# A change to a kernel

A Trainium2 kernel in raw Bass. Each change is traced through the code before it is run; then its result is given, and at the end why.

## The inputs

From the reference program:

~~~python
D_MODEL = 1024
BATCH = 1
SEQ = 256
DEPTH = 2
N_MEM = 256
D_MIX = D_MODEL
NSA_HEADS = 8
NSA_KV_HEADS = 2
NSA_GROUP = NSA_HEADS // NSA_KV_HEADS
HEAD_DIM = 64
D_NSA = NSA_HEADS * HEAD_DIM
D_KV = NSA_KV_HEADS * HEAD_DIM
ROT_DIM = HEAD_DIM // 4
ROPE_THETA = 500000.0
CMP_BLOCK = 32
CMP_STRIDE = 16
CMP_HIDDEN = 256
SEL_BLOCK = 64
SEL_TOPN = 16
WINDOW = 512
Q_BLOCK = 128
D_CONV = D_MIX // 4
CONV_WIDTH = 31
D_POOL = D_MIX // 4
POOL_WINDOWS = (2, 4, 8, 16)
POOL_GROUP = D_POOL // len(POOL_WINDOWS)
IN_SPLITS = (D_NSA,) + (D_KV,) * 6 + (3 * NSA_HEADS, D_CONV, D_CONV, D_POOL)
IN_OFFSETS = tuple(int(v) for v in np.cumsum(IN_SPLITS)[:-1])
D_IN = sum(IN_SPLITS)
XA_HEADS = 4
XA_HEAD_DIM = D_MODEL // XA_HEADS
PEER_HEADS = 8
PEER_KEYS = 128
PEER_EXPERTS = PEER_KEYS ** 2
PEER_QDIM = 256
PEER_HALF = PEER_QDIM // 2
PEER_TOPK = 16
TOKEN_CHUNK = 128
EPS = 1e-6
NEG = -1e30
FORCE = 1e4
kernel_name = 'hymba_style_nsa_conv_pool_peer_block'
~~~

The reference program's inputs, by name, type and shape:

~~~text
x: float32 [1, 256, 1024]
mem: float32 [1, 256, 1024]
positions: int32 [1, 256]
norm_mix_g: float32 [2, 1024]
w_in: float32 [2, 1024, 2072]
cmp_pe: float32 [2, 2, 32, 64]
cmp_w1: float32 [2, 2, 2048, 256]
cmp_w2: float32 [2, 2, 256, 64]
conv_w: float32 [2, 31, 256]
conv_b: float32 [2, 256]
conv_ln_g: float32 [2, 256]
conv_ln_b: float32 [2, 256]
conv_pw_w: float32 [2, 256, 256]
conv_pw_b: float32 [2, 256]
pool_w: float32 [2, 4, 64, 64]
pool_scale: float32 [2, 256]
w_out: float32 [2, 1024, 1024]
norm_xa_g: float32 [2, 1024]
norm_mem_g: float32 [2, 1024]
xa_wq: float32 [2, 1024, 1024]
xa_wkv: float32 [2, 1024, 2048]
xa_wo: float32 [2, 1024, 1024]
norm_ffn_g: float32 [2, 1024]
peer_wq: float32 [2, 1024, 2048]
peer_subkeys: float32 [2, 2, 128, 128]
peer_u: float32 [2, 16384, 1024]
peer_v: float32 [2, 16384, 1024]
final_g: float32 [1024]
~~~

## The kernel

This version passes the check below. Parts that the changes do not touch are left out, as marked.

~~~python
from contextlib import ExitStack
import math
import numpy as np
import concourse.bass as bass
from concourse import mybir
F32 = mybir.dt.float32
I32 = mybir.dt.int32
U32 = mybir.dt.uint32
ALU = mybir.AluOpType
ACT = mybir.ActivationFunctionType
AX = mybir.AxisListType
P = 128
D = 1024
KC = D // P
TILES = 2
S = TILES * P
# ... lines 17 to 29 left out
PAIRS = PH * TOPK
# ... lines 31 to 35 left out
B = 2
NB = PAIRS // B
QUARTER = NB // 4
AHEAD = 5
ROWS = AHEAD * B
# ... lines 41 to 59 left out
BLOCKS = ["ab", "zq", "zk1", "zk2", "ck", "cv", "wo0", "wo1", "xq0", "xq1", "xo0", "xo1", "pq0", "pq1", "pq2", "pq3"]
MEM_BLOCKS = ["mk0", "mk1", "mv0", "mv1"]
WHERE = {n: i for i, n in enumerate(BLOCKS + MEM_BLOCKS)}
STEP_JOBS = {
    "mem_turn": ["MT0", "MT1", "MT2", "MT3"], "mix_norm": ["NT0", "NT1"], "ab": ["AB"], "zq": ["ZQ"], "zk1": ["ZK1"],
    "zk2": ["ZK2"], "branch_gates": ["GT"], "turn_kv": ["KT", "QT", "PM"], "cmp_hidden": ["HID"],
    "cmp_hidden_turn": ["HT"], "cmp_kv": ["KC"],
# ... lines 67 to 71 left out
    "xa_turn": ["XT0", "XT1"], "xa_out": ["XO0", "XO1"], "xo0": ["XW0"], "xo1": ["XW1"],
    "mem_kv0": ["MK0"], "mem_kv1": ["MK1"], "mem_kv2": ["MK2"], "mem_kv3": ["MK3"],
    "mem_kv4": ["MV0"], "mem_kv5": ["MV1"], "mem_kv6": ["MV2"], "mem_kv7": ["MV3"],
    "ffn_norm": ["NF0", "NF1"], "pq0": ["PQ0"], "pq1": ["PQ1"], "pq2": ["PQ2"], "pq3": ["PQ3"],
    "sub_scores0": ["PK0"], "sub_scores1": ["PK1"], "sub_scores2": ["PK2"], "sub_scores3": ["PK3"],
# ... lines 77 to 79 left out
FIRST_JOBS = {"pq0_later": ["PQL"], "sub_scores0_later": ["PKL"]}
JOB_BLOCKS = {"AB": ["ab"], "ZQ": ["zq"], "ZK1": ["zk1"], "ZK2": ["zk2"], "HID": ["ck", "cv"], "WO0": ["wo0"],
              "WO1": ["wo1"], "XQ0": ["xq0"], "XQ1": ["xq1"], "XW0": ["xo0"], "XW1": ["xo1"], "PQ0": ["pq0"],
              "PQ1": ["pq1"], "PQ2": ["pq2"], "PQ3": ["pq3"], "MK0": ["mk0"], "MK2": ["mk1"], "MV0": ["mv0"],
# ... lines 84 to 90 left out
PLAN = ["mix_norm", "zq", "rank1", "rank_more1", "ab", "rank_pairs1", "rank_pairs_more1", "look_up1",
# ... lines 92 to 98 left out
        "xa_scores", "xa_turn", "xa_out", "xo0", "xo1", "ffn_norm", "pq0", "sub_scores0", "rank0", "rank_more0",
        "pq1", "rank_pairs0", "rank_pairs_more0", "sub_scores1", "look_up0", "look_up_more0", "gates0", "pq2",
        "sub_scores2", "pq3", "sub_scores3"]
MEM_PLAN = ["mix_norm", "zq", "rank1", "rank_more1", "ab", "rank_pairs1", "rank_pairs_more1", "look_up1",
            "look_up_more1", "conv_in", "gates1", "zk1", "rank2", "rank_more2", "rank_pairs2", "rank_pairs_more2",
            "look_up2", "look_up_more2", "zk2", "rope", "rank3", "rank_more3", "turn_kv", "rank_pairs3",
            "rank_pairs_more3", "branch_gates", "gates2", "gates3", "look_up3", "look_up_more3", "cmp_in",
            "cmp_hidden", "cmp_hidden_turn", "conv0", "conv1", "cmp_kv", "conv2", "conv3", "cmp_scores",
            "sel_scores", "sel_more", "sel_exps", "cmp_probs", "conv4", "conv5", "cmp_out", "sel_turn", "win_scores",
            "win_more", "win_exps", "conv6", "conv7", "sel_values0", "sel_values1", "sel_out", "conv_norm",
            "win_turn", "conv_act", "win_values0", "win_values1", "win_out", "small_branches", "mix_turn", "wo0",
            "wo1", "xa_norm", "xq0", "xq1", "xa_scores", "xa_turn", "xa_out", "xo0", "xo1", "mem_kv0", "mem_kv1",
            "mem_kv2", "mem_kv3", "mem_kv4", "mem_kv5", "mem_kv6", "mem_kv7", "ffn_norm", "pq0", "sub_scores0",
            "rank0", "rank_more0", "pq1", "rank_pairs0", "rank_pairs_more0", "sub_scores1", "look_up0",
            "look_up_more0", "gates0", "pq2", "sub_scores2", "pq3", "sub_scores3"]
FIRST_PLAN = ["mix_norm", "rope_tables", "zq", "mem_norm", "rope_sin", "ab", "conv_in", "zk1", "conv0", "conv1",
              "mem_turn", "zk2", "conv2", "conv3", "mem_gain", "mem_kv0", "rope", "turn_kv", "cmp_in",
              "branch_gates", "mem_kv1", "conv4", "conv5", "cmp_hidden", "sel_scores", "sel_more", "cmp_hidden_turn",
              "sel_exps", "mem_kv2", "conv6", "conv7", "cmp_kv", "sel_turn", "conv_norm", "cmp_scores", "win_scores",
# ... lines 118 to 127 stand in the diff
             "rank3", "rank_more3", "rank_pairs3", "rank_pairs_more3", "gates3", "look_up3", "look_up_more3",
             "first_out"]
LENGTH = {"mix_norm": 4, "ab": 4, "zq": 4, "zk1": 4, "zk2": 4, "conv_in": 0, "conv": 2, "rope": 3, "branch_gates": 0,
          "sel_exps": 0, "win_exps": 0, "sel_values": 4, "win_values": 4, "turn_kv": 5, "rank": 3, "rank_more": 2, "rank_pairs": 3, "rank_pairs_more": 3, "look_up": 3, "look_up_more": 3,
          "gates": 2, "first_out": 2, "cmp_in": 6, "cmp_hidden": 6,
          "cmp_hidden_turn": 2, "cmp_kv": 2, "cmp_scores": 4, "sel_scores": 4, "sel_more": 3, "cmp_probs": 3, "cmp_out": 3,
          "sel_turn": 4, "win_scores": 4, "win_more": 3, "sel_out": 2, "conv_norm": 4, "win_turn": 4, "conv_act": 3,
          "win_out": 2, "small_branches": 3, "mix_turn": 2, "wo": 9, "xa_norm": 7, "xq": 8, "xa_scores": 6,
# ... lines 136 to 141 stand in the diff
    for name, length in zip(plan, lengths):
        passed += length
        due = within * passed // sum(lengths)
        vector[name] = due - done
        tensor[name] = max(due - LAG, 0) - max(done - LAG, 0)
        done = due
    scalar = {**vector, "start": 0, plan[0]: vector[plan[0]] + AT_START}
# ... lines 149 to 155 stand in the diff
    TURN_PARTS.append(round((2 * math.pi - sum(TURN_PARTS)) * 2 ** _bits) / 2 ** _bits)
TURN_PARTS.append(2 * math.pi - sum(TURN_PARTS))
ROUNDER = 1.5 * 2 ** 23
SIGNALS = [
    "tile_consts_loaded", "smalls_loaded", "fixed_loaded", "ident_loaded", "mem_loaded", "final_gain_loaded",
    "x_loaded", "x_later_loaded", "out_stored", "mix_gain_loaded", "zq_half_loaded",
    "vector_step", "kv_rope_done", "cmp_in_built", "h_scaled", "cmp_max_taken", "cmp_probs_ready",
    "sel_scored", "win_scored", "o_mixed", "conv_out", "conv_var", "conv_affine", "conv_silu",
    "x_mixed", "x_attended", "norm_var", "norm_rstd", "xs_max", "xs_probs", "experts_ranked", "mem_gained",
    "rope_reduced", "zeroed", "routed",
    "scalar_step", "norm_squares", "norm_std", "x_normed", "z_copied", "gate_exp", "b_exp", "q_turned",
    "k_turned", "v_kept", "pool_kept", "cmp_hidden", "cmp_exp", "cmp_turned", "sel_exp", "sel_turned", "win_exp",
    "win_turned", "pool_mean", "conv_std", "conv_exp", "cat_ready", "xq_ready", "xs_exp", "xs_turned", "xo_ready",
    "pq_ready", "pk_ready", "gate_exps", "mem_turned", "mem_k_ready", "mem_v_ready", "rope_sin",
    "first_routed", "gates_ready", "gates_spread", "h_taken", "dots_done", "slots_free", "mem_g_kept",
    "gelu_done", "diag_done", "mem_g_loaded", "experts_added", "out_ready",
    "final_var", "final_std",
]
def build_program(nc, a):
    with ExitStack() as ctx:
# ... lines 176 to 179 left out
        uv_rows = sb("uv_rows", [P, ROWS, 2, D])
        w_ring = sb("w_ring", [P, RING, KC * BLK])
        zq_kept = sb("zq_kept", [P, KC * BLK // 2])
        mem_k = sb("mem_k", [P, KC, N_MEM])
        mem_v = sb("mem_v", [P, 2, D])
        xs = sb("xs", [P, TILES * D])
        h_t = sb("h_t", [P, KC, P])
# ... lines 187 to 197 left out
        h_scale = sb("h_scale", [P, 1])
# ... lines 199 to 202 left out
        diag = sb("diag", [P, ROWS, HT])
        ident_st = sb("ident_st", [P, HT])
        ident = sb("ident", [P, P])
# ... lines 206 to 208 left out
        fixed = sb("fixed", [P, HEADS + TOPK + HALF + 2 * KC])
# ... lines 210 to 215 left out
        st = sb("st", [P, 96])
# ... lines 217 to 219 left out
        act_b = sb("act_b", [P, AHEAD, B])
        gelu_b = sb("gelu_b", [P, AHEAD, B])
# ... lines 222 to 225 left out
        h_ps = psum("h_ps", [P, D])
# ... lines 227 to 238 left out
        xq_t = area3[:, 0:D].rearrange("p (c t) -> p c t", c=KC)
# ... lines 240 to 246 left out
        cat_t = h_t
        rope_tmp = [area2[:, 1024 + 160 * i:1184 + 160 * i].rearrange("p (h d) -> p h d", h=20) for i in range(4)]
        xo_t = cat_t
        landed = [ctx.enter_context(nc.semaphore(f"rows_landed{j}")) for j in range(ROWS)]
        sems = {n: ctx.enter_context(nc.semaphore(n)) for n in SIGNALS}
# ... lines 252 to 256 left out
        def small(name, lo=0, n=None):
            at, w = SMALL[name]
            return smalls[:, at + lo:at + (w if n is None else lo + n)]
        def tile_const(name, lo=0, n=None):
            at, w = TC[name]
            return tcon[:, at + lo:at + (w if n is None else lo + n)]
        def stage(dense, experts, mem_layer=None, first=False, last=False):
            plan = LAST_PLAN if last else FIRST_PLAN if first else PLAN if mem_layer is None else MEM_PLAN
            turns = {} if first else LAST_TURNS if last else TURNS if mem_layer is None else MEM_TURNS
            if dense is not None:
                layer, tile = dense // TILES, dense % TILES
            own_half = dense is not None and tile == 0
            step_jobs = {**STEP_JOBS, **(TILE0_JOBS if own_half else {}), **(FIRST_JOBS if first else {})}
            jobs = [job for name in plan for job in step_jobs.get(name, ())]
            blocks = [b for job in jobs for b in JOB_BLOCKS.get(job, ())]
            at = {n: i for i, n in enumerate(jobs)}
            places = FIRST_PLACES if first else [i % RING for i in range(len(blocks))]
            place = dict(zip(blocks, places))
            use = {b: places[:i + 1].count(places[i]) for i, b in enumerate(blocks)}
            def held_earlier(name):
                return next((b for b in blocks if place[b] == place[name] and use[b] == use[name] - 1), None)
            last_use = {b: LAST_USE[b] for b in blocks}
            if first:
                last_use["pq0"] = "PQL"
            score_jobs, score_heads, keys, key_chunks = (2, 4, P, 1) if own_half else (4, 2, S, 2)
            loads_smalls = own_half
            etile = experts % TILES if experts is not None else None
            mem_raw, mem_t, mem_g, mem_g_later = (
                uv_rows[:, i, :, :] if i == 0 else uv_rows[:, i, :, :].rearrange("p a (c m) -> p (a c) m", m=N_MEM)
                for i in range(4))
            if not first:
# ... lines 288 to 293 stand in the diff
                return (earlier + k) % ROWS
            def landed_by(k):
                return (served + k) // ROWS * 16 + 16
            def bank_of(job):
                return bank[at[job] % BANKS]
            def wait_filled(eng, job):
                eng.wait_ge(filled[at[job] % BANKS], at[job] // BANKS + 1)
            def wait_drained(eng, job):
                eng.wait_ge(drained[at[job] % BANKS], at[job] // BANKS + 1)
            def drain(ins, job):
                ins.then_inc(drained[at[job] % BANKS], 1)
            def place_rows(name):
                if place[name] < RING:
                    return w_ring[:, place[name], :]
                at_slot = SPARE_SLOT + 2 * (place[name] - RING)
                return uv_rows[:, at_slot:at_slot + 2, :, :].rearrange("p s a n -> p (s a n)")
            def weights(name):
                return place_rows(name).rearrange("p (c n) -> p c n", c=KC)
# ... lines 312 to 328 left out
            def run(eng, name, steps, batch_run):
                b = 0
                for step_name in ["start"] + plan:
                    if step_name in steps:
                        steps[step_name]()
                    n = turns.get(name, {}).get(step_name, 0)
                    if n:
                        batch_run(b, b + n)
                        b += n
                if experts is not None:
                    batch_run(b, NB)
            with nc.Block(no_gpsimd_drain=not last) as block:
                @block.sync
                def _(sp):
# ... lines 343 to 345 left out
                    def block_of(name, lo=0, n=KC * BLK):
                        src_layer = mem_layer if name in MEM_BLOCKS else layer
# ... lines 348 to 360 left out
                    if first:
                        sp.dma_start(xs[:, 0:D], a["x"][:, 0, :]).then_inc(sems["x_loaded"], 16)
                        sp.dma_start(ident[:, :], a["ident"]).then_inc(sems["ident_loaded"], 16)
# ... lines 364 to 374 left out
                    elif loads_smalls:
                        load_kept()
                        load_smalls(0, N_SMALL).then_inc(sems["smalls_loaded"], 16)
                    if dense is not None and not first:
                        load_tile_consts()
                    for i, name in enumerate(blocks):
                        if first and i < 3:
                            continue
                        if mem_layer == 1 and name == "mk0":
# ... lines 384 to 402 left out
                def _(pool):
                    def spread_gate(k, earlier=served):
                        nc.gpsimd.tensor_tensor(diag[:, slot_of(k, earlier), :], ident_st[:, :],
                                                gate[:, k:k + 1].to_broadcast([P, HT]), ALU.mult).then_inc(
                                                    sems["gates_spread"], 1)
# ... lines 408 to 412 left out
                    if first:
                        pool.wait_ge(sems["first_routed"], 1)
                        pool.wait_ge(sems["mem_g_kept"], 16)
                        for k in range(ROWS):
                            if k == 8:
                                pool.wait_ge(sems["first_routed"], 2)
                            for name, job in (("pq1", "PQ1"), ("pq2", "PQ2")):
# ... lines 420 to 423 left out
                        for k in range(ROWS):
                            spread_gate(k)
                        pool.wait_ge(sems["gates_spread"], ROWS)
                    else:
                        for k in range(ROWS, PAIRS):
                            if k % (PAIRS // 4) == 0:
                                pool.wait_ge(sems["gates_ready"], k // (PAIRS // 4))
                            pool.wait_ge(sems["slots_free"], k - ROWS + 1)
                            gather(k)
                            spread_gate(k)
                    if not first and not last:
                        pool.wait_ge(sems["gates_ready"], 4)
                        for k in range(ROWS):
                            pool.wait_ge(sems["slots_free"], PAIRS + k - ROWS + 1)
                            gather(k, served_next)
                            spread_gate(k, served_next)
                        pool.wait_ge(sems["gates_spread"], PAIRS)
                @block.vector
                def _(dve):
# ... lines 443 to 457 stand in the diff
                            for r in range(2):
                                part = xs[r * HT:(r + 1) * HT, etile * D + c * BLK:etile * D + (c + 1) * BLK]
                                v.tensor_tensor(part, part, acc_pe[c * HT:(c + 1) * HT, r * BLK:(r + 1) * BLK],
                                                ALU.add).then_inc(sems["experts_added"], 1)
                        dve.wait_ge(sems["experts_added"], 4)
                    norms = [0]
                    def norm_tail():
                        norms[0] += 1
                        dve.wait_ge(sems["norm_squares"], norms[0])
                        v.tensor_scalar(st[:, 1:2], st[:, 0:1], 1.0 / D, EPS, ALU.mult, ALU.add).then_inc(
                            sems["norm_var"], 1)
                        dve.wait_ge(sems["norm_std"], norms[0])
                        v.reciprocal(st[:, 3:4], st[:, 2:3]).then_inc(sems["norm_rstd"], 1)
                    def gain_rows(jobs2, gain):
                        for i, job in enumerate(jobs2):
                            wait_filled(dve, job)
                            ins = v.tensor_tensor(
                                h_t[:, 4 * i:4 * i + 4, :], bank_of(job)[:, :].rearrange("p (c t) -> p c t", c=4),
# ... lines 476 to 509 left out
                    def start():
                        if experts is not None:
                            experts_start()
                        if first:
# ... lines 514 to 517 left out
                            step.mark(v.tensor_tensor(ident_st[:, :], ident[:, 0:HT], ident[:, HT:P], ALU.add))
                            halves = ident[:, :].rearrange("p (k r i) -> p k r i", k=2, r=2)
# ... lines 520 to 525 left out
                    def mem_gain():
                        dve.wait_ge(sems["mem_turned"], 4)
                        for gained, of in ((mem_g, 0), (mem_g_later, 1)):
                            v.tensor_tensor(gained, mem_t, gain_mem[:, of * KC:(of + 1) * KC].unsqueeze(2).to_broadcast(
                                [P, KC, N_MEM]), ALU.mult).then_inc(sems["mem_gained"], 1)
                    def mix_norm():
# ... lines 532 to 594 left out
                    def cmp_kv():
                        wait_filled(dve, "KC")
                        step.mark(v.tensor_copy(cmp_kt[:, :], bank_of("KC")[:, 0:NC]))
                        ins = v.tensor_tensor(
                            cmp_vb[:, :, :].rearrange("p (k g) d -> p k g d", k=KV_HEADS),
                            bank_of("KC")[:, NC:NC + P].rearrange("p (k d) -> p k d", k=KV_HEADS).unsqueeze(2)
# ... lines 601 to 603 left out
                        drain(ins, "KC")
# ... lines 605 to 702 left out
                    def ffn_norm():
# ... lines 704 to 730 left out
                    def rank_half(groups, part):
                        if part == 1:
                            pass
                        elif groups[0] == 0:
                            dve.wait_ge(sems["pk_ready"], 1)
                        elif first:
# ... lines 737 to 775 left out
                            step(v.tensor_copy(expert_base[:, :], small("first")))
# ... lines 777 to 781 left out
                    def early_pairs():
# ... lines 783 to 792 left out
                        step(v.tensor_copy(expert_base[:, :], small("first")))
# ... lines 794 to 820 left out
                        dve.wait_ge(sems["final_std"], 1)
                        step(v.reciprocal(st[:, 3:4], st[:, 2:3]))
                        v.scalar_tensor_tensor(out=rows, in0=rows, scalar=st[:, 3:4], in1=final_gain,
                                               op0=ALU.mult, op1=ALU.mult).then_inc(sems["out_ready"], 1)
                    taps = [CONV_W * i // 8 for i in range(9)]
                    steps = {
                        "start": start, "rope_tables": rope_tables, "rope_sin": rope_sin, "mem_norm": mem_norm,
                        "mem_gain": mem_gain, "mix_norm": mix_norm, "conv_in": conv_in, "rope": rope, "branch_gates": branch_gates,
                        "cmp_in": cmp_inputs, "cmp_kv": cmp_kv,
                        "sel_scores": lambda: score_pairs("SS", "sel_scored", 0),
                        "sel_more": lambda: score_pairs("SS", "sel_scored", 1),
                        "win_more": lambda: score_pairs("SW", "win_scored", 1), "cmp_scores": cmp_scores,
                        "cmp_probs": cmp_probs, "cmp_out": lambda: branch_out("OC", 0, st[:, 24:32], o_sum),
                        "sel_out": sel_out, "win_scores": win_scores, "win_out": win_out,
                        "conv_norm": conv_norm,
                        "wo0": lambda: add_to_x("WO0", 0, "x_mixed"), "wo1": lambda: add_to_x("WO1", 1, "x_mixed"),
                        "xa_norm": xa_norm, "xa_scores": xa_scores, "xa_turn": xa_probs,
                        "xo0": lambda: add_to_x("XW0", 0, "x_attended"),
# ... lines 839 to 844 stand in the diff
                        steps[f"gates{i}"] = lambda i=i: expert_gates(i)
                        signal = "routed" if i else "first_routed"
                        for part, more in enumerate(("", "_more")):
                            groups, heads = range(4 * i, 4 * i + 4), range(2 * i, 2 * i + 2)
                            if first and i == 0:
                                groups, heads = range(0, 2), range(0, 1)
                            steps[f"rank{more}{i}"] = lambda g=groups, p=part: rank_half(g, p)
                            steps[f"rank_pairs{more}{i}"] = lambda h=heads, p=part: rank_pairs(h, p)
                            steps[f"look_up{more}{i}"] = lambda h=heads, s=signal, p=part: look_up(h, s, p)
                            if first and i == 0:
                                steps[f"rank{more}0_later"] = lambda p=part: rank_half(range(2, 4), p)
                                steps[f"rank_pairs{more}0_later"] = lambda p=part: rank_pairs(range(1, 2), p)
                                steps[f"look_up{more}0_later"] = lambda p=part: look_up(range(1, 2), "first_routed", p)
                    run(dve, "vector", steps, batch_run)
                    if experts is not None:
                        experts_end()
                    if last:
                        dve.wait_ge(sems["norm_squares"], 3)
                        v.scalar_tensor_tensor(out=st[:, 1:2], in0=st[:, 4:5], scalar=D * EPS, in1=st[:, 5:6],
                                               op0=ALU.add, op1=ALU.add).then_inc(sems["final_var"], 1)
                        dve.wait_ge(sems["final_std"], 2)
                        step(v.reciprocal(st[:, 3:4], st[:, 2:3]))
                        for c in range(2):
                            cols = slice(c * BLK, (c + 1) * BLK)
                            rows = xs[:, D + c * BLK:D + (c + 1) * BLK]
                            v.scalar_tensor_tensor(out=rows, in0=rows, scalar=st[:, 3:4], in1=final_gain[:, cols],
                                                   op0=ALU.mult, op1=ALU.mult).then_inc(sems["out_ready"], 1)
                        dve.wait_ge(sems["out_ready"], 3)
                @block.scalar
                def _(act):
# ... lines 875 to 881 stand in the diff
                                    act.wait_ge(sems["dots_done"], k + 1)
                                    s.activation(gelu_b[:, b % AHEAD, at_b], act_b[:, b % AHEAD, at_b],
                                                 ACT.Gelu_apprx_tanh, scale=h_scale[:, 0:1]).then_inc(
                                                     sems["gelu_done"], 1)
                                    act.wait_ge(sems["gelu_done"], b + k % B + 1)
                                    act.wait_ge(sems["gates_spread"], k - ROWS + 1)
# ... lines 888 to 900 stand in the diff
                                                 sems["diag_done"], 1)
                    norms = [0]
                    def norm(src, out, squares):
                        norms[0] += 1
                        s.activation(squares, src, ACT.Square, accum_out=st[:, 0:1]).then_inc(sems["norm_squares"], 1)
                        act.wait_ge(sems["norm_var"], norms[0])
                        s.activation(st[:, 2:3], st[:, 1:2], ACT.Sqrt).then_inc(sems["norm_std"], 1)
                        act.wait_ge(sems["norm_rstd"], norms[0])
                        s.activation(out, src, ACT.Copy, scale=st[:, 3:4]).then_inc(sems["x_normed"], 1)
                    def sqrt_table():
                        if first:
                            act.wait_ge(sems["zeroed"], 1)
                            s.activation(roots[:, 0:1], zero[:, 0:1], ACT.Sqrt)
                    def tile_norm():
                        norm(xs[:, tile * D:(tile + 1) * D], x_n, x_n)
                    def tile_rstd():
                        norms[0] += 1
# ... lines 918 to 946 left out
                    def mem_turn():
# ... lines 948 to 950 left out
                    def mix_norm():
# ... lines 952 to 959 left out
                    def copy_z(i):
                        if i and experts is not None:
# ... lines 962 to 1050 left out
                    def xa_out():
# ... lines 1052 to 1056 left out
                    def ffn_norm():
# ... lines 1058 to 1077 left out
                    steps = {
                        "first_out": first_out,
                        "start": start, "rope_sin": rope_sin, "mem_norm": mem_norm, "mem_turn": mem_turn,
                        "mix_norm": mix_norm, "conv_in": conv_in, "zq": lambda: copy_z(0),
# ... lines 1082 to 1089 left out
                        "win_exps": lambda: exp_heads("win_scored", "win_exp", 48), "win_turn": win_turn,
                        "conv_norm": conv_norm, "conv_act": conv_act, "small_branches": small_branches,
                        "mix_turn": lambda: copy_bank(cat_t[:, 0:4, :], "OT", "cat_ready", view=c_t(4)),
                        "xa_norm": xa_norm, "xa_scores": xa_scores, "xa_turn": xa_turn, "xa_out": xa_out,
                        "ffn_norm": ffn_norm,
                    }
                    for i in range(2):
                        steps[f"xq{i}"] = lambda i=i: copy_bank(xq_t[:, 4 * i:4 * i + 4, :], f"XQ{i}", "xq_ready",
                                                                view=c_t(4))
                    for i in range(8):
                        steps[f"mem_kv{i}"] = lambda i=i: mem_kv(i)
                    for i in range(4):
                        steps[f"pq{i}"] = lambda i=i: queries(f"PQ{i}", 4 * i, 4)
                        steps[f"gates{i}"] = lambda i=i: gate_exps(i)
                        steps[f"sub_scores{i}"] = lambda i=i: sub_scores(f"PK{i}", 4 * i, 4)
                    if first:
                        steps["pq0"] = lambda: queries("PQ0", 0, 2)
# ... lines 1107 to 1112 stand in the diff
                            act.wait_ge(sems["experts_added"], 2 * c + 2)
                            s.activation(junk[:, c * BLK:(c + 1) * BLK], xs[:, D + c * BLK:D + (c + 1) * BLK],
                                         ACT.Square, accum_out=st[:, 4 + c:5 + c]).then_inc(sems["norm_squares"], 1)
                        act.wait_ge(sems["final_var"], 2)
                        s.activation(st[:, 2:3], st[:, 1:2], ACT.Sqrt, scale=1.0 / D).then_inc(sems["final_std"], 1)
                @block.tensor
                def _(pe):
                    def batch_run(b0, b1):
                        for k in range(b0 * B, b1 * B):
# ... lines 1122 to 1128 stand in the diff
                                    mm = pe.matmul(acc_pe[c * HT:(c + 1) * HT, r * BLK:(r + 1) * BLK],
                                                   diag[tok, slot_of(k), :],
                                                   uv_rows[tok, slot_of(k), 1, c * BLK:(c + 1) * BLK], start=(k == 0),
                                                   stop=False, skip_group_check=True)
                            mm.then_inc(sems["slots_free"], 1)
                    def open_job(job):
                        if at[job] >= BANKS:
                            pe.wait_ge(drained[at[job] % BANKS], at[job] // BANKS)
                        return bank_of(job)
                    def close_job(mm, job):
                        mm.then_inc(filled[at[job] % BANKS], 1)
                    def need_weights(name):
                        pe.wait_ge(w_landed[place[name]], 16 * use[name])
                        return weights(name)
                    def turn(job, sources):
                        out = open_job(job)
                        for i, src in enumerate(sources):
                            mm = pe.transpose(out[:, i * P:(i + 1) * P], src, ident[:, :])
# ... lines 1147 to 1157 left out
                    def query_rows():
                        out, later = open_job("ZQ"), weights("zq")
                        kept = zq_kept[:, :].rearrange("p (c n) -> p c n", c=KC // 2)
                        for c in range(KC):
                            if c % 4 == 0:
                                if c:
                                    need_weights("zq")
                                elif own_half:
# ... lines 1166 to 1168 left out
                            w = kept[:, c, :] if c < KC // 2 else later[:, c, :]
                            mm = pe.matmul(out[:, :], h_t[:, c, :], w, start=(c == 0), stop=(c == KC - 1))
                        close_job(mm, "ZQ")
                    def rows_product(job, w, lhs):
                        close_job(product(open_job(job)[:, :], [(lhs[:, c, :], w[:, c, :]) for c in range(KC)]), job)
                    def cols_product(job, w, of=range(4)):
                        out = open_job(job)
                        for o in of:
                            mm = product(out[:, (o - of[0]) * P:(o - of[0] + 1) * P],
                                         [(w[:, c, o * P:(o + 1) * P], h_t[:, c, :]) for c in range(KC)])
                        close_job(mm, job)
                    def mem_turn():
                        for m in range(2):
                            turn_normed([f"MT{2 * m}", f"MT{2 * m + 1}"], mem_raw[:, m, :])
                    def mem_kv(i):
# ... lines 1184 to 1189 left out
                        if i < 4:
                            job = f"MK{i}"
                            out = open_job(job)
                            for n in range(2):
                                o = 2 * k + n
                                mm = product(out[:, n * N_MEM:(n + 1) * N_MEM],
                                             [(w[:, c, o * P:(o + 1) * P], mem_g[:, c, :]) for c in range(KC)])
                        else:
                            job = f"MV{i - 4}"
                            mm = product(open_job(job)[:, :],
                                         [(mem_g[:, c, k * P:(k + 1) * P], w[:, c, :]) for c in range(KC)])
# ... lines 1201 to 1208 left out
                    def keep_warm():
                        pe.wait_ge(sems["ident_loaded"], 16)
                        for _ in range(4):
                            pe.matmul(h_ps[:, 0:P], ident[:, :], ident[:, :], start=True, stop=True)
                    def mix_norm():
# ... lines 1214 to 1219 left out
                    def gate_products():
                        wg = small("wg").rearrange("p (c n) -> p c n", c=KC)
                        if loads_smalls:
                            pe.wait_ge(sems["smalls_loaded"], 16)
                        close_job(product(open_job("GT")[:, 0:24], [(h_t[:, c, :], wg[:, c, :]) for c in range(KC)]),
# ... lines 1225 to 1257 left out
                    def cmp_kv():
                        pe.wait_ge(sems["cmp_hidden"], 1)
                        wait_drained(pe, "HT")
                        out = open_job("KC")
# ... lines 1262 to 1269 left out
                        close_job(mm, "KC")
# ... lines 1271 to 1291 left out
                    def cmp_scores():
                        wait_drained(pe, "KC")
# ... lines 1294 to 1369 left out
                    def xa_out():
# ... lines 1371 to 1373 left out
                        for i in range(2):
                            out = open_job(f"XO{i}")
                            for k in range(4):
                                o = 4 * i + k
                                mm = product(out[:, k * P:(k + 1) * P],
                                             [(mem_v[:, m, o * P:(o + 1) * P], xprobs_t[:, o // 2, m, :])
                                              for m in range(2)])
                            close_job(mm, f"XO{i}")
                    def xo(i):
                        pe.wait_ge(sems["xo_ready"], 2)
                        rows_product(f"XW{i}", need_weights(f"xo{i}"), xo_t)
                    def sub_scores(job, lo, n, copies):
                        subk = small("subk").rearrange("p (e n) -> p e n", e=2)
                        pe.wait_ge(sems["pq_ready"], copies)
                        out = open_job(job)
                        for k in range(n):
                            j = lo + k
# ... lines 1391 to 1402 stand in the diff
                        "zk2": lambda: rows_product("ZK2", need_weights("zk2"), h_t),
                        "branch_gates": gate_products, "turn_kv": turn_kv, "cmp_hidden": cmp_hidden,
                        "cmp_hidden_turn": cmp_hidden_turn,
                        "sel_scores": lambda: scores("SS", 2), "cmp_kv": cmp_kv, "cmp_scores": cmp_scores,
                        "cmp_probs": cmp_probs, "sel_turn": lambda: turn_probs("TS", "sel_exp"), "cmp_out": cmp_out,
                        "win_scores": lambda: scores("SW", 3),
                        "win_turn": lambda: turn_probs("TW", "win_exp"),
                        "conv_norm": conv_norm,
                        "conv_act": conv_act, "small_branches": small_branches, "mix_turn": mix_turn,
                        "xa_norm": lambda: x_turned(["NX0", "NX1"], "x_mixed"), "xa_scores": xa_scores, "xa_turn": xa_turn,
                        "xa_out": xa_out, "ffn_norm": lambda: x_turned(["NF0", "NF1"], "x_attended"),
                    }
                    for i in range(2):
                        steps[f"sel_values{i}"] = lambda i=i: weighted("OS", 0, "sel_turned", i)
                        steps[f"win_values{i}"] = lambda i=i: weighted("OW", 1, "win_turned", i)
                        steps[f"wo{i}"] = lambda i=i: wo(i)
                        steps[f"xq{i}"] = lambda i=i: cols_product(f"XQ{i}", need_weights(f"xq{i}"))
                        steps[f"xo{i}"] = lambda i=i: xo(i)
                    for i in range(8):
                        steps[f"mem_kv{i}"] = lambda i=i: mem_kv(i)
                    for i in range(4):
                        steps[f"pq{i}"] = lambda i=i: cols_product(f"PQ{i}", need_weights(f"pq{i}"))
                        steps[f"sub_scores{i}"] = lambda i=i: sub_scores(f"PK{i}", 4 * i, 4, i + (2 if first else 1))
                    if first:
                        steps["pq0"] = lambda: cols_product("PQ0", need_weights("pq0"), range(0, 2))
                        steps["pq0_later"] = lambda: cols_product("PQL", need_weights("pq0"), range(2, 4))
                        steps["sub_scores0"] = lambda: sub_scores("PK0", 0, 2, 1)
                        steps["sub_scores0_later"] = lambda: sub_scores("PKL", 2, 2, 2)
                    run(pe, "tensor", steps, batch_run)
            nc.gpsimd.sem_clear(range(stage_sems[0], stage_sems[-1] + 1))
            nc.all_engine_barrier(sem_only=True)
        stage(0, None, mem_layer=0, first=True)
        stage(1, 0, mem_layer=1)
# ... lines 1436 to 1466 left out
def kernel(**inputs):
# ... lines 1468 to 1471 left out
    blocks = np.zeros((DEPTH * len(WHERE), P, KC * BLK), np.float32)
# ... lines 1473 to 1506 left out
    fixed = np.concatenate([
        head_mask, np.tile(np.arange(TOPK, dtype=np.float32), (P, 1)), np.tile(freqs, (P, 1)),
        given["norm_mem_g"].reshape(DEPTH, KC, P).transpose(2, 0, 1).reshape(P, DEPTH * KC)], 1)
    arrays = {
# ... lines 1511 to 1514 left out
        "ident": np.eye(P, dtype=np.float32), "fixed": fixed,
# ... lines 1516 to 1525 left out
    args["mem_gained"] = nc.dram_tensor("mem_gained", (P, KC * N_MEM), F32, kind="Internal").ap()
# ... lines 1527 to 1530 left out
~~~

## The check

Each version is built for the chip and then run in the instruction-level simulator with its race detector on. The run must end, and the outputs must be finite and agree with the reference within bounds. A version can fail by a data race, a semaphore race, a deadlock, NaN or inf, wrong values, a read of memory that it has not written, or a refusal by the build. The simulator fills memory that was never written with NaN and refuses most reads of bytes that still belong to an earlier tile.

## Change 1, to the kernel above

~~~diff
--- before.py
+++ after.py
@@ -118,10 +118,11 @@
               "win_more", "win_exps", "mem_kv3", "cmp_probs", "conv_act", "sel_values0", "sel_values1", "cmp_out",
               "win_turn", "sel_out", "win_values0", "win_values1", "win_out", "small_branches", "mix_turn", "wo0",
               "wo1", "mem_kv4", "xa_norm", "mem_kv5", "xq0", "xq1", "xa_scores", "mem_kv6", "xa_turn", "mem_kv7",
-              "xa_out", "xo0", "xo1", "keep_warm", "ffn_norm", "pq0", "sub_scores0", "rank0", "early_pairs",
-              "rank_more0", "rank_pairs0", "rank_pairs_more0", "look_up0", "look_up_more0", "pq0_later", "pq1",
-              "sub_scores0_later", "rank0_later", "rank_more0_later", "rank_pairs0_later", "rank_pairs_more0_later",
-              "look_up0_later", "look_up_more0_later", "pq2", "gates0", "sub_scores1", "pq3", "sub_scores2",
+              "xa_out", "xo0", "xo1", "keep_warm", "ffn_norm", "pq0", "sub_scores0", "h_turn", "rank0",
+              "early_pairs", "rank_more0", "rank_pairs0", "rank_pairs_more0", "look_up0", "look_up_more0",
+              "pq0_later", "pq1", "sub_scores0_later", "rank0_later", "rank_more0_later", "rank_pairs0_later",
+              "rank_pairs_more0_later", "look_up0_later", "look_up_more0_later", "early_dots0", "pq2", "gates0",
+              "early_dots1", "early_scales0", "early_dots2", "early_scales1", "sub_scores1", "pq3", "sub_scores2",
               "sub_scores3"]
 LAST_PLAN = ["rank1", "rank_more1", "rank_pairs1", "rank_pairs_more1", "gates1", "look_up1", "look_up_more1",
              "rank2", "rank_more2", "rank_pairs2", "rank_pairs_more2", "gates2", "look_up2", "look_up_more2",
@@ -136,6 +137,8 @@
           "xa_turn": 4, "xa_out": 4, "xo": 9, "ffn_norm": 8, "pq": 8, "sub_scores": 2, "mem_kv": 8}
 LAG = 1
 AT_START = 1
+EARLY = 3
+SCALED = 2
 def spread(plan, within):
     lengths = [LENGTH[name if name in LENGTH else name.rstrip("0123456789")] for name in plan]
     vector, tensor, done, passed = {"start": AT_START}, {}, 0, 0
@@ -149,7 +152,11 @@
     tensor[plan[0]] += AT_START
     return {"vector": vector, "scalar": scalar, "tensor": tensor}
 TURNS = spread(PLAN, NB - 2)
-MEM_TURNS = spread(MEM_PLAN, NB - 2)
+MEM_TURNS = spread(MEM_PLAN, NB - 2 - EARLY + AT_START)
+MEM_TURNS["vector"]["start"] = EARLY
+MEM_TURNS["scalar"]["start"] = MEM_TURNS["tensor"]["start"] = SCALED
+for _engine in ("scalar", "tensor"):
+    MEM_TURNS[_engine][MEM_PLAN[0]] += EARLY - AT_START - SCALED
 LAST_TURNS = spread(LAST_PLAN, 21)
 TURN_PARTS = [6.25]
 for _bits in (10, 20):
@@ -288,6 +295,7 @@
                 mem_g = area2[:, :].rearrange("p (c m) -> p c m", c=KC)
             def ranked(q):
                 return q if q else 2 if first else 4
+            dotted, scaled = (EARLY, SCALED) if mem_layer == 1 else (0, 0)
             served = experts * PAIRS if experts is not None else 0
             served_next = served + PAIRS if experts is not None else 0
             def slot_of(k, earlier=served):
@@ -443,15 +451,21 @@
                     v = nc.vector
                     step = Steps(dve, sems["vector_step"])
                     def batch_run(b0, b1):
-                        for k in range(b0 * B, b1 * B):
+                        for k in range(max(b0, dotted) * B, b1 * B):
                             dve.wait_ge(landed[slot_of(k)], landed_by(k))
                             u_row = uv_rows[:, slot_of(k), 0, :]
                             v.tensor_tensor_reduce(u_row, u_row, h_ps[:, :], 1.0, 0.0, ALU.mult, ALU.add,
                                                    act_b[:, k // B % AHEAD, k % B:k % B + 1]).then_inc(
                                                        sems["dots_done"], 1)
                     def experts_start():
-                        step(v.tensor_copy(h_scale[:, :], st[:, 3:4]))
-                        dve.wait_ge(sems["h_taken"], 1)
+                        if not dotted:
+                            step(v.tensor_copy(h_scale[:, :], st[:, 3:4]))
+                            dve.wait_ge(sems["h_taken"], 1)
+                    def early_dots(b):
+                        if b == 0:
+                            step(v.tensor_copy(h_scale[:, :], st[:, 3:4]))
+                            dve.wait_ge(sems["h_taken"], 1)
+                        batch_run(b, b + 1)
                     def experts_end():
                         dve.wait_ge(sems["slots_free"], PAIRS)
                         for c in range(2):
@@ -839,6 +853,8 @@
                         "xo1": lambda: add_to_x("XW1", 1, "x_attended"),
                         "ffn_norm": ffn_norm, "first_out": first_out, "early_pairs": early_pairs,
                     }
+                    for i in range(EARLY):
+                        steps[f"early_dots{i}"] = lambda i=i: early_dots(i)
                     for i in range(8):
                         steps[f"conv{i}"] = lambda i=i: conv_taps(taps[i], taps[i + 1])
                     for i in range(4):
@@ -875,7 +891,7 @@
                     s = nc.scalar
                     step = Steps(act, sems["scalar_step"])
                     def batch_run(b0, b1):
-                        for b in range(b0, b1):
+                        for b in range(max(b0, scaled), b1):
                             if last and b == NB - 1:
                                 for k in range(b * B, b * B + B):
                                     at_b = slice(k % B, k % B + 1)
@@ -888,13 +904,16 @@
                                     s.activation(diag[:, slot_of(k), :], diag[:, slot_of(k), :], ACT.Copy,
                                                  scale=gelu_b[:, b % AHEAD, at_b]).then_inc(sems["diag_done"], 1)
                                 return
-                            act.wait_ge(sems["dots_done"], b * B + B)
+                            if b >= dotted:
+                                act.wait_ge(sems["dots_done"], (b - dotted) * B + B)
                             s.activation(gelu_b[:, b % AHEAD, :], act_b[:, b % AHEAD, :],
                                          ACT.Gelu_apprx_tanh, scale=h_scale[:, 0:1]).then_inc(
                                              sems["gelu_done"], 1)
-                            act.wait_ge(sems["gelu_done"], b + 1)
+                            act.wait_ge(sems["gelu_done"], b - scaled + 1)
                             for k in range(b * B, b * B + B):
-                                if k >= ROWS:
+                                if first:
+                                    act.wait_ge(sems["gates_spread"], k + 1)
+                                elif k >= ROWS:
                                     act.wait_ge(sems["gates_spread"], k - ROWS + 1)
                                 s.activation(diag[:, slot_of(k), :], diag[:, slot_of(k), :], ACT.Copy,
                                              scale=gelu_b[:, b % AHEAD, k % B:k % B + 1]).then_inc(
@@ -1107,6 +1126,8 @@
                         steps["pq0_later"] = lambda: queries("PQL", 2, 2)
                         steps["sub_scores0"] = lambda: sub_scores("PK0", 0, 2)
                         steps["sub_scores0_later"] = lambda: sub_scores("PKL", 2, 2)
+                    for i in range(SCALED):
+                        steps[f"early_scales{i}"] = lambda i=i: batch_run(i, i + 1)
                     run(act, "scalar", steps, batch_run)
                     if last:
                         for c in range(2):
@@ -1122,7 +1143,8 @@
                             if last and k >= PAIRS - 3 * B and k % B == 0:
                                 for _ in range(3):
                                     pe.matmul(bank[0][:, :], ident[:, :], mem_v[:, 0, 0:BLK], start=True, stop=True)
-                            pe.wait_ge(sems["diag_done"], k + 1)
+                            if k >= scaled * B:
+                                pe.wait_ge(sems["diag_done"], k - scaled * B + 1)
                             for c in range(2):
                                 for r in range(2):
                                     tok = slice(r * HT, (r + 1) * HT)
@@ -1391,12 +1413,14 @@
                             mm = product(out[:, k * P:(k + 1) * P], [(pq_t[:, j, :], subk[:, j % 2, :])])
                         close_job(mm, job)
                     def start():
-                        if experts is not None:
-                            for c in range(KC):
-                                mm = pe.transpose(h_ps[:, c * P:(c + 1) * P], h_t[:, c, :], ident[:, :])
-                            mm.then_inc(sems["h_taken"], 1)
+                        if experts is not None and not dotted:
+                            h_turn()
+                    def h_turn():
+                        for c in range(KC):
+                            mm = pe.transpose(h_ps[:, c * P:(c + 1) * P], h_t[:, c, :], ident[:, :])
+                        mm.then_inc(sems["h_taken"], 1)
                     steps = {
-                        "start": start, "mem_turn": mem_turn, "mix_norm": mix_norm, "keep_warm": keep_warm,
+                        "start": start, "mem_turn": mem_turn, "mix_norm": mix_norm, "keep_warm": keep_warm, "h_turn": h_turn,
                         "ab": lambda: cols_product("AB", need_weights("ab")),
                         "zq": query_rows,
                         "zk1": lambda: rows_product("ZK1", need_weights("zk1"), h_t),
~~~

### Trace

1. The diff by hunk.
   - FIRST_PLAN gains `h_turn` after `sub_scores0`, `early_dots0` after `look_up_more0_later`, and `early_dots1`, `early_scales0`, `early_dots2`, `early_scales1` after `gates0`.
   - `EARLY = 3` and `SCALED = 2` are new, and MEM_TURNS is recomputed.
   - `dotted, scaled` is (3, 2) for `mem_layer == 1`, else (0, 0).
   - Vector: `batch_run` starts at `dotted`. `experts_start` skips the `h_scale` copy and `h_taken` wait there. `early_dots` is new.
   - Scalar: `batch_run` starts at `scaled`, with shifted `dots_done` and `gelu_done` counts, and waits on `gates_spread` in the first stage.
   - Tensor: the `diag_done` wait shifts by `scaled * B`, and `h_turn` is split out of `start`.
   - Buffers touched: `h_ps`, `h_scale`, `act_b`, `gelu_b`, `diag`, `uv_rows`.

2. Which stage runs which work? In the first stage `turns = {}`, and `experts` is None, so the closing `batch_run(b, NB)` is skipped. Expert work there comes only from named steps: dots for k=0..5 and scales for k=0..3. `stage(1, 0, mem_layer=1)` has served = 0, so k=0..9 map to slots 0..9 in both stages. Dots resume at k=6, scales at b=2 (k=4), and matmuls cover every k. No k is skipped or repeated.

3. Counts in the first stage. Dots b=0 raises `dots_done` to 2, b=1 to 4, b=2 to 6. Scalar b=0 waits for 2 and b=1 for 4. `gelu_done` waits are 1 and 2. `gates_spread` waits for k=0..3 are 1..4, and the pool raises it to 10.

4. Counts in stage 1, if the signals start at zero. Scalar b=2 has no dots wait, because its dots belong to the previous stage. Its gelu wait is 2-2+1 = 1. Then b=3 waits for `dots_done` (3-3)*2+2 = 2, which k=6,7 supply. A middle batch b=30 waits for 56, and dots up to k=61 give 62-6 = 56. The last, b=63, waits for 122 = 128-6. Tensor k=0..3 has no wait, k=4 waits for `diag_done` 1, and k=127 waits for 124 = 128-4. `slots_free` still reaches 128, as `experts_end` and the pool need. For other stages both offsets are 0 and the old formulas return.

5. Does `h_ps` hold the right data? `keep_warm` writes `h_ps[:, 0:P]` earlier on the same tensor queue; `h_turn` comes later and matmuls complete in program order. `h_turn` reads `h_t` after `pq0`, which has already consumed the same chunks, so the gained rows are ordered before it. Its last transpose raises `h_taken`, and `early_dots(0)` waits for 1. The eight transposes complete in order, so that one increment covers all. In stage 1 the printed tensor code writes `h_ps` only in `keep_warm` (not in MEM_PLAN) and in the guarded `h_turn`. The contents therefore last until k=127. Aliases in the omitted declarations cannot be checked.

6. `h_scale`: `early_dots(0)` copies `st[:, 3:4]` through `step(...)`. The old code read that column in the next stage's start, so it already had to survive to the end of the first stage. The scalar reads `h_scale` after `dots_done` 2, behind the copy. Stage 1 does not rewrite it, and stage 2 copies afresh.

7. Can the gather and early dots deadlock? Vector `early_dots0` stands before `gates0` and waits for `landed[0]` and `landed[1]` at 16. The pool needs `first_routed` 1 and `mem_g_kept` for the first gathers, both earlier work. `first_routed` 2 at k=8 comes from `look_up_more0`, also before `early_dots0`. Waits on PQ1 or PQ2 depend on the tensor queue, which waits for no dots in this stage. The exact body (lines 420 to 423) is left out. A gates wait placed before the gathers would close a cycle with `early_dots0`, but the printed shape puts gathers first and spreads in a second loop, and no printed line shows such a wait.

8. The scalar queue: `early_scales0` waits for `gates_spread` 1, which needs all ten gathers issued. Those may need PQ2 filled. `pq2` precedes `early_scales0` in the plan and its scalar copy is already issued. Vector `gates0` also precedes it, with its scalar partner `gates0` earlier. `sub_scores1` and later copies are only delayed. The tensor queue may stall on undrained banks there, but PQ2 is before that point. No cycle.

9. Who orders `diag`? The pool writes it in `spread_gate`, and the scalar rewrites slots 0..3 in place after `gates_spread` k+1. Counted increments of pool instructions could finish out of order across cores, but an instruction completes only when all eight cores signal. Each spread is one increment in queue order. In stage 1 slots 4..9 are scaled without a wait; the pool's closing `pool.wait_ge(sems["gates_spread"], ROWS)` in the first stage covers them.

10. Does the stage boundary cover the last early dots? They may be the vector engine's final work in the first stage, k=4,5, and no one waits for `dots_done` 6 before `sem_clear`. In-order issue alone would not prove completion. The block is built with `no_gpsimd_drain=not last`, which exempts only the pool from the end drain. So the end of the block must drain compute engines before the clear, and it covers `act_b`, `diag` and the `dots_done` increments.

11. Ring reuse. In stage 1, k=10 gathers into slot 0 after `slots_free` 1. The tensor raised that after reading slot 0's V row and `diag`, with the dot finished a stage earlier. `act_b` index 0 is rewritten at b=5 only after that landing, and its gelu read was in the first stage. V rows for k=0..5 reach the tensor engine without a landed wait, but early dots waited on the same gathers.

12. Turns. If PAIRS is 128, NB is 64 and the new argument is 60. Vector sums to 3+60 = 63, scalar to 2+(1+60) = 63, tensor to 2+1+59 = 62. `MEM_PLAN[0]` gains 3-1-2 = 0. After a step with cumulative x, vector is at 3+x, scalar 3+x, tensor 2+x; before they were 1+x, 1+x and x (for x at least 1). The relative distances are equal, so the five-batch ring sees no new cycle. At start the vector's three batches are empty, and the tensor's two need no signal.

13. Do skipped waits expose `h_t`? `experts_start` held the vector engine until `h_t` was transposed. In stage 1 the transpose is a stage back, so gain writes are safe. Other waits on `h_taken` would hang, but none is printed. New operands are the old instruction forms in the same memories, so legality is unchanged.

14. Weighing: all counts close at first, middle and last trips. The riskiest new access is the tensor's unwaited read of `diag` and V rows for k=0..3 in stage 1. It is closed by the `gates_spread` and `landed` waits in the first stage plus the draining block end and `nc.all_engine_barrier(sem_only=True)`. The remaining risk lies in omitted lines. The forecast is that the check passes.

Verdict before the run: it passes the check (chance of passing: 84 in 100).

### Result

The version passed the check.

## Why change 1 passed

A near version failed with a data race:

~~~text
RaceCondition: Single-core race (core 0)
READ(h_scale) without proper synchronization with prior op WRITE(h_scale) which is DVE instruction #278, but this READ is only synchronized with DVE instructions through #277.
Prior Instruction I-2424 : DVE TensorCopy out=[dt.float32@h_scale_set:[[1, 128], [1, 1]]] in=[dt.float32@st_set+3:[[96, 128], [1, 1]]]  update:S[vector_step]++1
Current Instruction I-3283 : ACT Activation out=[dt.float32@gelu_b_set:[[10, 128], [1, 2]]] in=[dt.float32@act_b_set:[[10, 128], [1, 2]], 0, dt.float32@h_scale_set:[[1, 128], [1, 1]], 0] func=ActivationFunctionType.Gelu_apprx_tanh  update:S[gelu_done]++1
~~~

From that version to this one (the hunks that bear on the fault; 4 others are left out):

~~~diff
--- before.py
+++ after.py
@@ -123,5 +123,6 @@
               "pq0_later", "pq1", "sub_scores0_later", "rank0_later", "rank_more0_later", "rank_pairs0_later",
               "rank_pairs_more0_later", "look_up0_later", "look_up_more0_later", "early_dots0", "pq2", "gates0",
-              "early_dots1", "early_dots2", "sub_scores1", "pq3", "sub_scores2", "sub_scores3"]
+              "early_dots1", "early_scales0", "early_dots2", "early_scales1", "sub_scores1", "pq3", "sub_scores2",
+              "sub_scores3"]
 LAST_PLAN = ["rank1", "rank_more1", "rank_pairs1", "rank_pairs_more1", "gates1", "look_up1", "look_up_more1",
              "rank2", "rank_more2", "rank_pairs2", "rank_pairs_more2", "gates2", "look_up2", "look_up_more2",
@@ -293,5 +296,5 @@
             def ranked(q):
                 return q if q else 2 if first else 4
-            dotted = EARLY if mem_layer == 1 else 0
+            dotted, scaled = (EARLY, SCALED) if mem_layer == 1 else (0, 0)
             served = experts * PAIRS if experts is not None else 0
             served_next = served + PAIRS if experts is not None else 0
@@ -456,9 +459,11 @@
                                                        sems["dots_done"], 1)
                     def experts_start():
-                        step(v.tensor_copy(h_scale[:, :], st[:, 3:4]))
                         if not dotted:
+                            step(v.tensor_copy(h_scale[:, :], st[:, 3:4]))
                             dve.wait_ge(sems["h_taken"], 1)
                     def early_dots(b):
-                        dve.wait_ge(sems["h_taken"], 1)
+                        if b == 0:
+                            step(v.tensor_copy(h_scale[:, :], st[:, 3:4]))
+                            dve.wait_ge(sems["h_taken"], 1)
                         batch_run(b, b + 1)
                     def experts_end():
@@ -887,5 +892,5 @@
                     step = Steps(act, sems["scalar_step"])
                     def batch_run(b0, b1):
-                        for b in range(b0, b1):
+                        for b in range(max(b0, scaled), b1):
                             if last and b == NB - 1:
                                 for k in range(b * B, b * B + B):
@@ -1120,4 +1127,6 @@
                         steps["sub_scores0"] = lambda: sub_scores("PK0", 0, 2)
                         steps["sub_scores0_later"] = lambda: sub_scores("PKL", 2, 2)
+                    for i in range(SCALED):
+                        steps[f"early_scales{i}"] = lambda i=i: batch_run(i, i + 1)
                     run(act, "scalar", steps, batch_run)
                     if last:
~~~

The change could most easily break at the first Gelu of stage 1, because `if b >= dotted:` drops the `dots_done` wait for batches whose dots ran a stage earlier. In the near version `step(v.tensor_copy(h_scale[:, :], st[:, 3:4]))` still stood unconditionally in `experts_start`, so stage 1 wrote `h_scale` on the vector engine. Its scalar `batch_run` began at b=0 with no wait on that engine. The message names this pair: I-2424, the DVE copy (#278) that increments `vector_step`, and I-3283, the ACT Gelu that is synchronized only through #277.

Here the copy sits in `early_dots` under `if b == 0:` in the first stage, ahead of the dots. There dotted is 0, so `act.wait_ge(sems["dots_done"], (b - dotted) * B + B)` waits for 2 at b=0 and 4 at b=1, both raised behind the copy. In stage 1 `if not dotted:` suppresses any second write, and `range(max(b0, scaled), b1)` makes b=2 the first Gelu. That Gelu still has no dots wait, but its last `h_scale` writer lies before the stage end with `nc.all_engine_barrier(sem_only=True)`.

The deciding rule comes from the message and the skill: engines are ordered only by semaphores, so a removed wait also drops every other write that it covered, unless another wait, a drain or a barrier still covers it.

On a chip. No chip run of this version is shown, and a pass in the simulator leaves that open.

The trace in hindsight. The forecast was right. Step 6 decided it: the copy precedes the wait for `dots_done` 2, and stage 1 does not rewrite `h_scale`. Step 4 recounts correctly: waits of 56 at b=30 and 122 at b=63. Step 12 also holds: 63, 63 and 62 batches. 

Step 7 rested on left-out lines 420 to 423, and step 10 inferred the drain at the block end. The pass settles both for the simulator: no cycle arose, and the dots for k=4,5 were ordered before stage 1. Step 14 ranked the unwaited tensor reads above `h_scale`, the place where the near version failed.

To carry over. When work moves into an earlier stage and its wait is dropped from the later one, list every operand that the wait covered, scale operands included, and check that each one's last write moved with the work.
